# A change to a kernel

A Trainium2 kernel in raw Bass. Each change is traced through the code before it is run; then its result is given, and at the end why.

## The inputs

From the reference program:

~~~python
D_MODEL = 1024
BATCH = 1
SEQ = 256
DEPTH = 1
SC_WIDTH = D_MODEL
CONV_K = 3
GMLP_WIDTH = D_MODEL
GMLP_GROUPS = 8
GMLP_GROUP_DIM = GMLP_WIDTH // GMLP_GROUPS
CHUNK = 128
N_EXPERTS = 32
TOP_K = 4
D_FF = D_MODEL
SWIGLU_LIMIT = 7.0
SWIGLU_ALPHA = 1.702
MOE_BLOCK = 256
NORM_EPS = 1e-6
D_IN = 3 * SC_WIDTH + 2 * GMLP_WIDTH + 2 * D_MODEL
kernel_name = "hybrid_conv_gmlp_moe_adaln_trunk"
_drawn_inputs = setup_inputs
def setup_inputs(seed: int = 0) -> dict:
    key = jax.random.key(seed)
    ks = jax.random.split(key, 19)
    def nrm(k, shape, std):
        return jax.random.normal(k, shape, jnp.float32) * std
    return {
        "x": nrm(ks[0], (BATCH, SEQ, D_MODEL), 1.0),
        "c": nrm(ks[1], (BATCH, D_MODEL), 1.0),
        "w_ada": nrm(ks[2], (DEPTH, D_MODEL, 6 * D_MODEL), 0.5 * D_MODEL ** -0.5),
        "b_ada": nrm(ks[3], (DEPTH, 6 * D_MODEL), 0.1),
        "norm_mix_g": 1.0 + nrm(ks[4], (DEPTH, D_MODEL), 0.05),
        "w_in": nrm(ks[5], (DEPTH, D_MODEL, D_IN), D_MODEL ** -0.5),
        "conv_w": nrm(ks[6], (DEPTH, CONV_K, SC_WIDTH), CONV_K ** -0.5),
        "w_spatial": nrm(ks[7], (DEPTH, GMLP_GROUPS, CHUNK, CHUNK), CHUNK ** -0.5),
        "b_spatial": 1.0 + nrm(ks[8], (DEPTH, GMLP_GROUPS, CHUNK), 0.1),
        "ln_v_g": 1.0 + nrm(ks[9], (DEPTH, GMLP_WIDTH), 0.05),
        "w_out": nrm(ks[10], (DEPTH, D_MODEL, D_MODEL), D_MODEL ** -0.5),
        "norm_ffn_g": 1.0 + nrm(ks[11], (DEPTH, D_MODEL), 0.05),
        "router_w": nrm(ks[12], (DEPTH, D_MODEL, N_EXPERTS), D_MODEL ** -0.5),
        "router_b": nrm(ks[13], (DEPTH, N_EXPERTS), 0.01),
        "w_gate_up": nrm(ks[14], (DEPTH, N_EXPERTS, D_MODEL, 2 * D_FF), D_MODEL ** -0.5),
        "b_gate_up": nrm(ks[15], (DEPTH, N_EXPERTS, 2 * D_FF), 0.02),
        "w_down": nrm(ks[16], (DEPTH, N_EXPERTS, D_FF, D_MODEL), D_FF ** -0.5),
        "b_down": nrm(ks[17], (DEPTH, N_EXPERTS, D_MODEL), 0.02),
        "final_norm_g": 1.0 + nrm(ks[18], (D_MODEL,), 0.05),
    }
def setup_inputs(seed=0):
    import zlib
    import numpy as np
    out = dict(_drawn_inputs(seed))
    spreads = {}
    factors = {'b_spatial': 3.601, 'ln_v_g': 6.097, 'router_b': 11.754, 'b_gate_up': 8.0, 'b_down': 8.0}
    for name, (base, spread) in spreads.items():
        noise = np.random.default_rng([zlib.crc32(name.encode()), seed]).standard_normal(out[name].shape)
        drawn = base * np.exp(spread * noise) if base else spread * noise
        out[name] = __import__('jax').numpy.asarray(drawn.astype(out[name].dtype))
    for name, factor in factors.items():
        out[name] = (out[name] * factor).astype(out[name].dtype)
    return out
~~~

## The kernel

This version passes the check below. Parts that the changes do not touch are left out, as marked.

~~~python
import concourse.bass as bass
from concourse import mybir
from contextlib import ExitStack
def hybrid_trunk(nc, x_in, c_in, w_ada, b_ada, norm_mix_g, w_in, conv_w, w_spatial, b_spatial, ln_v_g,
                 w_out, norm_ffn_g, router_w, router_b, w_gate_up, b_gate_up, w_down, b_down,
                 final_norm_g, out):
    f32, i32, u32 = mybir.dt.float32, mybir.dt.int32, mybir.dt.uint32
    ALU, ACT, AX = mybir.AluOpType, mybir.ActivationFunctionType, mybir.AxisListType
    ds = bass.ds
    P = 128
    DEPTH, D, D_IN = w_in.shape
    T = x_in.shape[1]
    E = router_w.shape[2]
    FF = w_down.shape[2]
    NG = w_spatial.shape[1]
    TOP_K = 4
    LIMIT, ALPHA, EPS = 7.0, 1.702, 1e-6
    TA = T // P
# ... lines 19 to 26 stand in the diff
    SECTIONS = [SC_C, SC_X, SC_B, GATE_A, U_, GATE_B]
    NS = len(SECTIONS)
    UW = KT * HALF
    RING = 8
# ... lines 31 to 39 left out
    with ctx:
        def sb(name, shape, dt=f32):
            return ctx.enter_context(nc.sbuf_tensor(name, shape, dt))
        def sem(name):
            return ctx.enter_context(nc.semaphore(name))
        W = sb("W", [P, SLOTS * UW])
        x_sb = sb("x_sb", [P, TA, D])
        HV = sb("HV", [P, TA, D])
        hT = sb("hT", [P, KT, T])
        mT = sb("mT", [P, KT, T])
        mod = sb("mod", [P, 3, HALF])
        EW = sb("EW", [P, 3 * HALF])
        b_gu = sb("b_gu", [P, HALF])
        ident = sb("ident", [P, P])
        iota = sb("iota", [P, CAP])
        pos = sb("pos", [P, TA, E])
        wts = sb("wts", [P, TA, E])
        cols = sb("cols", [P, 5 * KT])
        stat = sb("stat", [P, 64])
        rounds = sb("rounds", [1, E], i32)
# ... lines 60 to 65 left out
        ws_nat = tmp[:, 0:D].rearrange("p (g s) -> p g s", g=NG)
        bs_all = tmp[:, 3 * D:4 * D].rearrange("p (g t) -> p g t", g=NG)
        wsT = tmp[:, 4 * D:5 * D].rearrange("p (g t) -> p g t", g=NG)
        lng = tmp[:, 5 * D:6 * D]
# ... lines 70 to 76 stand in the diff
        rb = late[:, 7 * P + E:7 * P + 2 * E]
        cT = late[:, 7 * P + 2 * E:7 * P + 2 * E + KT]
# ... lines 79 to 83 left out
        rows = EW[0:5 * KT, HALF:HALF + P]
# ... lines 85 to 92 left out
        topi = mod[:, 0, 12 * E + 16:12 * E + 32].bitcast(u32).rearrange("p (a j) -> p a j", a=TA)
        topf = mod[:, 0, 12 * E + 32:12 * E + 48].rearrange("p (a j) -> p a j", a=TA)
# ... lines 95 to 119 stand in the diff
        s_x = sem("s_x"); s_rows = sem("s_rows"); s_bada = sem("s_bada"); s_gffn = sem("s_gffn")
        s_ws = sem("s_ws"); s_bs = sem("s_bs"); s_lng = sem("s_lng"); s_rw = sem("s_rw")
        s_bgu = sem("s_bgu"); s_bdn = sem("s_bdn"); s_gfin = sem("s_gfin"); s_out = sem("s_out")
# ... lines 123 to 129 stand in the diff
        xnT_done = sem("xnT_done"); rowsT_done = sem("rowsT_done"); cols_ready = sem("cols_ready")
# ... lines 131 to 133 left out
        wsT_done = sem("wsT_done"); wsT_ready = sem("wsT_ready")
# ... lines 135 to 140 left out
        mix_done = sem("mix_done"); gm_done = sem("gm_done"); gm_sb = sem("gm_sb")
        x2_ready = sem("x2_ready"); x2_sq = sem("x2_sq"); x2_var = sem("x2_var"); x2_std = sem("x2_std")
        fs_row = sem("fs_row"); fs_done = sem("fs_done"); fh_done = sem("fh_done")
        h2_ready = sem("h2_ready"); h2T_done = sem("h2T_done"); h2T_act = sem("h2T_act"); h2T_dve = sem("h2T_dve")
# ... lines 145 to 151 stand in the diff
        s_down = [sem(f"s_down{q}") for q in range(4)]
        s_ready = sem("s_ready"); sw_ready = sem("sw_ready"); sel_ready = sem("sel_ready")
        gathered = sem("gathered"); hg_ready = sem("hg_ready"); hTg_done = sem("hTg_done")
        hTg_ready = sem("hTg_ready"); gate_done = sem("gate_done"); gmin_ready = sem("gmin_ready")
        sig_ready = sem("sig_ready"); gs_ready = sem("gs_ready"); swT_done = sem("swT_done")
# ... lines 157 to 168 stand in the diff
        in_v = w_in[0].rearrange("(k p) n -> p k n", p=P)
# ... lines 170 to 181 left out
            return act_order.index((h, s, b)) + 1
# ... lines 183 to 188 stand in the diff
                if kind == "ada":
                    src = ada_v[h, :, :, 4 * HALF * s:4 * HALF * (s + 1)]
                    dst = slot(n % RING).rearrange("p (k n) -> p k n", k=2)
                else:
                    c0 = (s * D if kind == "in" else 0) + h * HALF
                    src = (in_v if kind == "in" else out_v)[:, :, c0:c0 + HALF]
                    dst = slot(n % RING).rearrange("p (k n) -> p k n", k=KT)
# ... lines 196 to 203 left out
            def load_down(e, qs):
                for q in qs:
                    sp.dma_start(w_half(DOWN_SLOT, slice(2 * q, 2 * q + 2)),
                                 dn_v[e, q, :, :, :]).then_inc(s_down[q], 16)
            sp.wait_ge(unit_used, NU - RING + 4)
            load_gate_up(0, 0)
            sp.wait_ge(m_ready, NH * NH)
            load_down(0, (0, 1, 2))
# ... lines 212 to 218 stand in the diff
            with sp.Fori(1, E // 2) as i:
                for r in range(2):
                    e = 2 * i + r
                    sp.wait_ge(passed, e - 1)
                    load_gate_up(e, r)
                    sp.wait_ge(passed, e)
# ... lines 225 to 232 left out
        def _(pool):
            done = [0]
            def one(ins, signal):
                ins.then_inc(pool_step, 1)
                done[0] += 1
                pool.wait_ge(pool_step, done[0])
                if signal is not None:
                    pool.nop().then_inc(signal, 1)
            G_ = nc.gpsimd
            one(G_.memset(ident[:, :], 0.0), None)
            one(G_.affine_select(out=ident[:, :], in_=ident[:, :], compare_op=ALU.not_equal, fill=1.0,
                                 base=0, pattern=[[-1, P]], channel_multiplier=1), c_ident)
# ... lines 245 to 247 left out
            one(G_.affine_select(out=ws_nat, in_=ws_nat, compare_op=ALU.is_ge, fill=0.0,
                                 base=0, pattern=[[0, NG], [-1, P]], channel_multiplier=1), ws_masked)
            one(G_.memset(below, 1.0), None)
# ... lines 251 to 277 stand in the diff
            gf = norm_ffn_g[0].rearrange("(j n) -> j n", j=NH)
            for j in range(NH):
                act.dma_start(gffn[32 * j:32 * j + 32, :], gf[j].partition_broadcast(32)).then_inc(s_gffn, 16)
            act.dma_start(rw, router_w[0].rearrange("(k p) e -> p k e", p=P)).then_inc(s_rw, 16)
            act.dma_start(rb, router_b[0].partition_broadcast(P)).then_inc(s_rw, 16)
            act.dma_start(b_gu[:, :], b_gate_up[0].rearrange("e (j n) -> (e j) n", j=4)).then_inc(s_bgu, 16)
            act.wait_ge(s_x, 16)
# ... lines 285 to 345 left out
            for b in (2, 3):
                A(hT[:, 2 * b:2 * b + 2, :], B[b][:, :].rearrange("p (k t) -> p k t", t=T), ACT.Copy).then_inc(h2T_act, 1)
            act.wait_ge(top_ready, 1)
            for a in range(TA):
                A(topw[:, a, :], top[:, a, 0:TOP_K], ACT.Exp, bias=negm[:, a:a + 1],
                  accum_out=esum[:, a:a + 1]).then_inc(exp_done, 1)
# ... lines 352 to 401 stand in the diff
                    act.wait_ge(x3_var, a + 1)
                    A(stat[:, STD3 + a:STD3 + a + 1], stat[:, VAR3 + a:VAR3 + a + 1], ACT.Sqrt).then_inc(x3_std, 1)
        @block.vector
        def _(dve):
            V = nc.vector
            steps = [0]
            def step(ins):
                steps[0] += 1
                ins.then_inc(dve_step, 1)
                dve.wait_ge(dve_step, steps[0])
            dve.wait_ge(x_sq, TA)
            V.tensor_scalar(stat[:, VAR:VAR + TA], stat[:, SS:SS + TA], 1.0 / D, EPS, ALU.mult, ALU.add).then_inc(x_var, 1)
            dve.wait_ge(x_std, 1)
            step(V.reciprocal(stat[:, RST:RST + TA], stat[:, STD:STD + TA]))
            for a in range(TA):
                V.tensor_scalar(HV[:, a, :], x_sb[:, a, :], stat[:, RST + a:RST + a + 1], None, ALU.mult).then_inc(xn_ready, 1)
            dve.wait_ge(rowsT_done, 1)
# ... lines 419 to 427 stand in the diff
                dve.wait_ge(ada_done, i + 1)
                V.tensor_tensor(mod[:, i, :], B[7][:, :], mod[:, i, :], ALU.add).then_inc(mod_ready, 1)
# ... lines 430 to 434 left out
            V.scalar_tensor_tensor(scm.rearrange("p (j q) -> p j q", j=NH), mt[:, 2:4, :, 0], 1.0,
                                   cols[:, 0:KT].rearrange("p (j q) -> p j q", j=NH), ALU.add, ALU.mult).then_inc(scale_ready, 1)
            dve.wait_ge(scale_ready, 1)
            dve.wait_ge(xnT_done, 1)
# ... lines 439 to 444 stand in the diff
            dve.wait_ge(v_sq, TA)
            V.tensor_scalar(stat[:, VVAR:VVAR + TA], stat[:, VSS:VSS + TA], 1.0 / D, EPS, ALU.mult, ALU.add).then_inc(v_var, 1)
# ... lines 447 to 549 left out
            for a in range(TA):
                V.tensor_reduce(wts[:, a, :], oh[:, a].rearrange("p j e -> p e j"), AX.X, ALU.add).then_inc(wts_ready, 1)
            dve.wait_ge(rank_done, 1)
# ... lines 553 to 642 stand in the diff
            expert(E - 2, 0)
            expert(E - 1, 1, last=True)
            for n in range(TA * NH):
                a, h = n // NH, n % NH
                cs = slice(h * HALF, (h + 1) * HALF)
                dve.wait_ge(y_all, 1)
# ... lines 649 to 652 left out
            for a in range(TA):
# ... lines 654 to 660 left out
                for h in range(NH):
                    cs = slice(h * HALF, (h + 1) * HALF)
                    V.scalar_tensor_tensor(x_sb[:, a, cs], x_sb[:, a, cs], stat[:, RST3 + a:RST3 + a + 1],
                                           slot(GATE_SLOT[0])[:, cs], ALU.mult, ALU.mult).then_inc(o_ready, 1)
        @block.tensor
        def _(pe):
            M = nc.tensor.matmul
            TR = nc.tensor.transpose
            def arrived(n):
                pe.wait_ge(s_slot[n % RING], 16 * (n // RING + 1))
# ... lines 671 to 680 stand in the diff
                    c = T * (k % 2) + P * a
                    t = TR(B[k // 2][:, c:c + P], HV[:, a, k * P:(k + 1) * P], ident[:, :])
            t.then_inc(xnT_done, 1)
            def modulation(i):
# ... lines 685 to 700 left out
                pe.nop().then_inc(ada_done, 1)
            modulation(0)
            pe.wait_ge(mod_ready, 1)
            for q in range(QW):
                t = TR(B[7][:, P * q:P * q + P], mod[:, 0, P * q:P * q + P], ident[:, :])
# ... lines 706 to 712 stand in the diff
# ... lines 713 to 715 left out
                for a in range(TA):
                    for k in range(KT):
                        t = M(B[4 + 2 * h + a][:, :], hT[:, k, a * P:(a + 1) * P], w[:, k, :], start=(k == 0), stop=(k == KT - 1))
# ... lines 719 to 724 stand in the diff
# ... lines 725 to 732 left out
            for h in range(NH):
                for i, s in enumerate(SECTIONS):
                    n = unit_no[("in", s, h)]
                    arrived(n)
# ... lines 737 to 742 stand in the diff
# ... lines 743 to 756 left out
# ... lines 757 to 769 stand in the diff
# ... lines 770 to 776 left out
                pe.nop().then_inc(unit_used, 1)
# ... lines 778 to 789 stand in the diff
                for a in range(TA):
                    c = T * (k % 2) + P * a
# ... lines 792 to 809 left out
            M(B[6][:, E:2 * E], ones, mask[:, 0, :], start=False, stop=True)
            M(B[6][:, 2 * E:3 * E], ones, mask[:, 0, :], start=True, stop=False)
# ... lines 812 to 828 stand in the diff
            t.then_inc(wT_done, 1)
            pe.wait_ge(wT_ready, 1)
# ... lines 831 to 835 left out
            pe.wait_ge(hg_ready, 1)
# ... lines 837 to 936 stand in the diff
# ... lines 937 to 952 left out
~~~

## The check

Each version is built for the chip and then run in the instruction-level simulator with its race detector on. The run must end, and the outputs must be finite and agree with the reference within bounds. A version can fail by a data race, a semaphore race, a deadlock, NaN or inf, wrong values, a read of memory that it has not written, or a refusal by the build. The simulator fills memory that was never written with NaN and refuses most reads of bytes that still belong to an earlier tile.

## Change 1, to the kernel above

~~~diff
--- before.py
+++ after.py
@@ -19,8 +19,12 @@
     KT = D // P
     HALF = 512
     NH = D // HALF
-    CAP = 64
+    CAP = 32
     MAXR = T // CAP
+    NQ = P // CAP
+    QC = D // NQ
+    KQ = QC // P
+    ALL_ROUNDS = T * TOP_K // CAP + E
     QW = HALF // P
     assert DEPTH == 1 and T == 2 * P and D == 2 * HALF and FF == D and NG == KT and E == 32
     SC_X, SC_B, SC_C, U_, V_, GATE_A, GATE_B = range(7)
@@ -70,7 +74,6 @@
         late = tmp[:, 6 * D:8 * D]
         below = late[:, 0:P]
         ones = late[:, P:2 * P]
-        first = late[:, 2 * P:3 * P]
         rw = late[:, 3 * P:3 * P + KT * E].rearrange("p (k e) -> p k e", k=KT)
         cond = late[:, 5 * P:5 * P + KT * 32].rearrange("p (k r) -> p k r", k=KT)
         stack = late[:, 7 * P:7 * P + E]
@@ -95,25 +98,21 @@
         topw = mod[:, 0, 12 * E + 48:12 * E + 56].rearrange("p (a j) -> p a j", a=TA)
         negm = mod[:, 0, 12 * E + 56:12 * E + 58]
         esum = mod[:, 0, 12 * E + 58:12 * E + 60]
-        cnt = [mod[0:1, 0, 12 * E + 64:13 * E + 64], mod[0:1, 0, 13 * E + 64:14 * E + 64]]
+        over = mod[0:1, 0, 0:E * (MAXR - 1)].rearrange("p (e m) -> p e m", e=E)
+        nover = mod[0:1, 0, E * (MAXR - 1):E * MAXR]
         def w_half(n, rows_):
             return slot(n, 2).rearrange("p (k n) -> p k n", k=KT)[:, rows_, :]
         GATE_SLOT, UP_SLOT, DOWN_SLOT = (4, 0), (6, 2), 8
         work = mT[:, :, :].rearrange("p k t -> p (k t)")
         S = work[:, 0:256].rearrange("p (a s) -> p a s", a=TA)
         Sw = work[:, 256:512].rearrange("p (a s) -> p a s", a=TA)
-        SwT = [work[:, 512 + 256 * r:768 + 256 * r] for r in range(2)]
-        hg = work[:, 1024:1536]
-        hTg = work[:, 1536:2048].rearrange("p (q s) -> p q s", q=QW)
-        work2 = hT[:, :, :].rearrange("p k t -> p (k t)")
-        sel = [work2[:, 256 * r:256 * (r + 1)].rearrange("p (j s) -> p j s", j=4) for r in range(2)]
-        actT = work2[:, 512:1024].rearrange("p (q s) -> p q s", q=QW)
-        y = work2[:, 1024:1536]
-        yx = work2[:, 1536:2048]
-        hTx = mod[:, 0, :].rearrange("p (q s) -> p q s", q=QW)
-        SwTx = mod[:, 1, 0:256]
-        kept = mod[:, 1, 256:256 + P]
-        gs, sg, ua = EW[:, 0:HALF], EW[:, HALF:2 * HALF], EW[:, 2 * HALF:3 * HALF]
+        SwT = work[:, 512:512 + T]
+        hg = work[:, 768:768 + QC]
+        hTg = work[:, 1024:1024 + QC].rearrange("p (q s) -> p q s", q=KQ)
+        actT = work[:, 1280:1280 + QC].rearrange("p (q s) -> p q s", q=KQ)
+        sel = [work[:, 1536 + P * r:1536 + P * (r + 1)].rearrange("p (j s) -> p j s", j=4) for r in range(2)]
+        y = hT[:, :, :].rearrange("p k t -> p (k t)")[:, 0:D]
+        gs, sg, ua = EW[:, 0:QC], EW[:, HALF:HALF + QC], EW[:, 2 * HALF:2 * HALF + QC]
         B = [ctx.enter_context(nc.psum_tensor(f"B{n}", [P, HALF], f32)) for n in range(8)]
         Yb = [[B[2 * a + g] for g in range(NH)] for a in range(TA)]
         G, Ub, Db, Xb = B[4], B[5], B[6], B[7]
@@ -123,7 +122,7 @@
         s_slot = [sem(f"s_slot{n}") for n in range(RING)]
         unit_used = sem("unit_used")
         c_ident = sem("c_ident"); c_iota = sem("c_iota"); c_late = sem("c_late"); pool_step = sem("pool_step")
-        ws_masked = sem("ws_masked"); first_kept = sem("first_kept")
+        ws_masked = sem("ws_masked")
         dve_step = sem("dve_step")
         act_step = sem("act_step")
         x_sq = sem("x_sq"); x_var = sem("x_var"); x_std = sem("x_std"); xn_ready = sem("xn_ready")
@@ -145,7 +144,7 @@
         part_done = sem("part_done"); part_ready = sem("part_ready"); lg_done = sem("lg_done")
         top_ready = sem("top_ready"); exp_done = sem("exp_done"); mask_ready = sem("mask_ready")
         wts_ready = sem("wts_ready"); rank_done = sem("rank_done"); wT_done = sem("wT_done")
-        wT_ready = sem("wT_ready"); table_ready = sem("table_ready"); y_zero = sem("y_zero")
+        wT_ready = sem("wT_ready"); table_ready = sem("table_ready"); y_zero = sem("y_zero"); pos_moved = sem("pos_moved"); over_ready = sem("over_ready")
         y_open = sem("y_open")
         s_gate = [[sem(f"s_gate{r}{q}") for q in range(4)] for r in range(2)]
         s_up = [[sem(f"s_up{r}{q}") for q in range(4)] for r in range(2)]
@@ -157,12 +156,6 @@
         swT_ready = sem("swT_ready"); up_done = sem("up_done"); clip_done = sem("clip_done")
         act_ready = sem("act_ready"); actT_done = sem("actT_done"); actT_ready = sem("actT_ready")
         down_done = sem("down_done"); y_ready = sem("y_ready"); passed = sem("passed")
-        x_s = sem("x_s"); x_gath = sem("x_gath"); x_hg = sem("x_hg")
-        x_hTd = sem("x_hTd"); x_hT = sem("x_hT"); x_sw = sem("x_sw"); x_gate = sem("x_gate")
-        x_gmin = sem("x_gmin"); x_sig = sem("x_sig"); x_gs = sem("x_gs"); x_up = sem("x_up")
-        x_clip = sem("x_clip"); x_act = sem("x_act"); x_actTd = sem("x_actTd"); x_actT = sem("x_actT")
-        x_down = sem("x_down"); x_y = sem("x_y"); x_swTd = sem("x_swTd"); x_swT = sem("x_swT")
-        x_end = sem("x_end")
         y_all = sem("y_all"); gf_done = sem("gf_done"); gf_sb = sem("gf_sb"); x3_ready = sem("x3_ready")
         x3_sq = sem("x3_sq"); x3_var = sem("x3_var"); x3_std = sem("x3_std"); o_ready = sem("o_ready")
         ada_v = w_ada[0].rearrange("(q k p) n -> q p k n", k=2, p=P)
@@ -183,6 +176,13 @@
         block = ctx.enter_context(nc.Block())
         @block.sync
         def _(sp):
+            sp.dma_start(x_sb[:, :, :], x_in[0].rearrange("(a p) n -> p a n", p=P)).then_inc(s_x, 16)
+            sp.dma_start(rows[0:KT, :], norm_mix_g[0].rearrange("(k p) -> k p", p=P)).then_inc(s_rows, 16)
+            sp.dma_start(rows[KT:4 * KT, :], conv_w[0].rearrange("j (k p) -> (j k) p", p=P)).then_inc(s_rows, 16)
+            sp.dma_start(rows[4 * KT:5 * KT, :], c_in[0].rearrange("(k p) -> k p", p=P)).then_inc(s_rows, 16)
+            ba = b_ada[0].rearrange("(i j n) -> j i n", i=3, j=4)
+            for j in range(4):
+                sp.dma_start(mod[32 * j:32 * j + 32, :, :], ba[j].partition_broadcast(32)).then_inc(s_bada, 16)
             for n, (kind, s, h) in enumerate(units):
                 if n >= RING:
                     sp.wait_ge(unit_used, n - RING + 1)
@@ -212,7 +212,6 @@
             sp.wait_ge(unit_used, NU)
             load_gate_up(1, 1)
             sp.wait_ge(table_ready, 1)
-            sp.wait_ge(first_kept, 1)
             load_down(0, (3,))
             sp.wait_ge(passed, 1)
             load_down(1, range(4))
@@ -251,27 +250,19 @@
             one(G_.affine_select(out=below, in_=below, compare_op=ALU.is_gt, fill=0.0,
                                  base=0, pattern=[[1, P]], channel_multiplier=-1), None)
             one(G_.memset(ones, 1.0), None)
-            one(G_.memset(first, 0.0), None)
             one(G_.memset(stack, 0.0), None)
             for j in range(4):
                 v = stack[32 * j:32 * j + 32, :]
                 one(G_.affine_select(out=v, in_=v, compare_op=ALU.not_equal, fill=1.0,
-                                     base=0, pattern=[[-1, E]], channel_multiplier=1), None)
-                one(G_.memset(first[32 * j:32 * j + 1, :], 1.0), c_late if j == 3 else None)
+                                     base=0, pattern=[[-1, E]], channel_multiplier=1), c_late if j == 3 else None)
             pool.wait_ge(lg_done, 1)
             one(G_.memset(y, 0.0), y_zero)
-            one(G_.memset(SwT[1], 0.0), y_zero)
-            one(G_.tensor_copy(kept, first), first_kept)
+            one(G_.memset(SwT, 0.0), y_zero)
+            pool.nop().then_inc(y_ready, NQ)
+            pool.nop().then_inc(swT_ready, 1)
         @block.scalar
         def _(act):
             A = nc.scalar.activation
-            act.dma_start(x_sb[:, :, :], x_in[0].rearrange("(a p) n -> p a n", p=P)).then_inc(s_x, 16)
-            act.dma_start(rows[0:KT, :], norm_mix_g[0].rearrange("(k p) -> k p", p=P)).then_inc(s_rows, 16)
-            act.dma_start(rows[KT:4 * KT, :], conv_w[0].rearrange("j (k p) -> (j k) p", p=P)).then_inc(s_rows, 16)
-            act.dma_start(rows[4 * KT:5 * KT, :], c_in[0].rearrange("(k p) -> k p", p=P)).then_inc(s_rows, 16)
-            ba = b_ada[0].rearrange("(i j n) -> j i n", i=3, j=4)
-            for j in range(4):
-                act.dma_start(mod[32 * j:32 * j + 32, :, :], ba[j].partition_broadcast(32)).then_inc(s_bada, 16)
             act.dma_start(ws_nat, w_spatial[0].rearrange("g t s -> t g s")).then_inc(s_ws, 16)
             act.dma_start(bs_all, b_spatial[0].partition_broadcast(P)).then_inc(s_bs, 16)
             act.dma_start(lng, ln_v_g[0].partition_broadcast(P)).then_inc(s_lng, 16)
@@ -352,50 +343,43 @@
             act.wait_ge(wT_done, 1)
             A(wT, B[7][0:E, 0:T], ACT.Copy).then_inc(wT_ready, 1)
             act.wait_ge(gathered, 1)
-            A(hg, Db[:, :], ACT.Copy).then_inc(hg_ready, 1)
-            nx = act.alloc_register("act_rounds")
-            act.reg_mov(nx, 0)
-            def expert(e, r, last=False):
-                act.wait_ge(gmin_ready, e + 1)
+            A(hg, Db[:, 0:QC], ACT.Copy).then_inc(hg_ready, 1)
+            rnd = act.alloc_register("act_round")
+            act.reg_mov(rnd, 0)
+            def one_round(last=False):
+                n = act.snap(rnd, min_val=0, max_val=ALL_ROUNDS)
+                act.wait_ge(gmin_ready, n + 1)
                 A(sg, gs, ACT.Sigmoid, scale=ALPHA).then_inc(sig_ready, 1)
-                act.wait_ge(swT_done, e + 1)
-                A(SwT[r], Xb[:, 0:T], ACT.Copy).then_inc(swT_ready, 1)
                 if not last:
-                    act.wait_ge(gathered, e + 2)
-                    A(hg, Db[:, :], ACT.Copy).then_inc(hg_ready, 1)
-                act.wait_ge(actT_done, e + 1)
-                A(actT, Xb[:, :].rearrange("p (q s) -> p q s", q=QW), ACT.Copy).then_inc(actT_ready, 1)
-                act.wait_ge(down_done, e + 1)
-                A(y, Db[:, :], ACT.Copy).then_inc(y_ready, 1)
+                    act.wait_ge(gathered, n + 2)
+                    A(hg, Db[:, 0:QC], ACT.Copy).then_inc(hg_ready, 1)
+                act.wait_ge(actT_done, n + 1)
+                A(actT, Xb[:, 0:QC].rearrange("p (q s) -> p q s", q=KQ), ACT.Copy).then_inc(actT_ready, 1)
+                act.wait_ge(swT_done, n + 1)
+                A(SwT, Ub[:, 0:T], ACT.Copy).then_inc(swT_ready, 1)
+                act.wait_ge(down_done, n + 1)
+                for g in range(NQ // 2):
+                    A(y[CAP * g:CAP * g + CAP, QC * g:QC * g + QC], Db[CAP * g:CAP * g + CAP, 0:QC], ACT.Copy).then_inc(y_ready, 1)
+                act.reg_add(rnd, rnd, 1)
+            def expert(e, last=False):
                 more = act.value_load(rounds[0:1, ds(e, 1)], min_val=0, max_val=MAXR - 1)
                 with act.If(more > 0):
                     with act.Fori(0, more):
-                        n = act.snap(nx, min_val=0, max_val=(MAXR - 1) * E)
-                        act.wait_ge(x_gath, n + 1)
-                        A(hg, Xb[:, :], ACT.Copy).then_inc(x_hg, 1)
-                        act.wait_ge(x_gmin, n + 1)
-                        A(sg, gs, ACT.Sigmoid, scale=ALPHA).then_inc(x_sig, 1)
-                        act.wait_ge(x_actTd, n + 1)
-                        A(actT, Xb[:, :].rearrange("p (q s) -> p q s", q=QW), ACT.Copy).then_inc(x_actT, 1)
-                        act.wait_ge(x_swTd, n + 1)
-                        A(SwTx, Xb[:, 0:T], ACT.Copy).then_inc(x_swT, 1)
-                        act.wait_ge(x_down, n + 1)
-                        A(yx, Db[:, :], ACT.Copy).then_inc(x_y, 1)
-                        act.wait_ge(x_end, n + 1)
-                        act.reg_add(nx, nx, 1)
+                        one_round()
+                one_round(last)
             act.wait_ge(table_ready, 1)
             with act.Fori(0, E // 2 - 1) as i:
                 for r in range(2):
-                    expert(2 * i + r, r)
-            expert(E - 2, 0)
-            expert(E - 1, 1, last=True)
+                    expert(2 * i + r)
+            expert(E - 2)
+            expert(E - 1, last=True)
             for h in range(NH):
                 act.wait_ge(gf_done, h + 1)
                 A(HV[:, 0, h * HALF:(h + 1) * HALF], B[4 + h][:, :], ACT.Copy).then_inc(gf_sb, 1)
             for n in range(TA * NH):
                 act.wait_ge(x3_ready, n + 1)
                 a, h = n // NH, n % NH
-                A(sg if n % 2 else gs, x_sb[:, a, h * HALF:(h + 1) * HALF], ACT.Square,
+                A(EW[:, HALF * (n % 2):HALF * (n % 2) + HALF], x_sb[:, a, h * HALF:(h + 1) * HALF], ACT.Square,
                   accum_out=stat[:, SS3 + 2 * a + h:SS3 + 2 * a + h + 1]).then_inc(x3_sq, 1)
                 act.wait_ge(x3_sq, n + 1)
                 if n % NH == NH - 1:
@@ -419,9 +403,6 @@
             V.tensor_copy(cols[:, :], B[6][:, 0:5 * KT]).then_inc(cols_ready, 1)
             dve.wait_ge(silu_done, 1)
             V.tensor_copy(cond, cT.unsqueeze(2).broadcast_to([P, KT, 32])).then_inc(cond_ready, 1)
-            dve.wait_ge(wsT_done, 1)
-            for b in range(2):
-                V.tensor_copy(wsT[:, 4 * b:4 * b + 4, :], B[4 + b][:, :].rearrange("p (g t) -> p g t", t=P)).then_inc(wsT_ready, 1)
             def add_bias(i):
                 if i == 0:
                     dve.wait_ge(s_bada, 64)
@@ -439,6 +420,9 @@
             for k in range(KT // 2):
                 V.tensor_scalar(hT[:, k, :], B[k // 2][:, T * (k % 2):T * (k % 2) + T],
                                 scm[:, k:k + 1], shm[:, k:k + 1], ALU.mult, ALU.add).then_inc(hT_dve, 1)
+            dve.wait_ge(wsT_done, 1)
+            for b in range(2):
+                V.tensor_copy(wsT[:, 4 * b:4 * b + 4, :], B[2 + b][:, :].rearrange("p (g t) -> p g t", t=P)).then_inc(wsT_ready, 1)
             dve.wait_ge(v_gelu, TA * NH)
             step(V.tensor_tensor(stat[:, NMU:NMU + TA], stat[:, VS:VS + 4:2], stat[:, VS + 1:VS + 4:2], ALU.add))
             V.tensor_scalar(stat[:, NMU:NMU + TA], stat[:, NMU:NMU + TA], -1.0 / D, None, ALU.mult).then_inc(v_mu, 1)
@@ -553,90 +537,64 @@
             step(V.scalar_tensor_tensor(pos[:, :, :], B[6][:, 0:TA * E].rearrange("p (a e) -> p a e", a=TA), 1.0, mask, ALU.add, ALU.mult))
             step(V.tensor_scalar(pos[:, :, :], pos[:, :, :], -1.0, None, ALU.add))
             dve.wait_ge(wts_ready, TA)
-            def select(e, dst, signal):
-                for a in range(TA):
-                    o = dst[:, a, :].rearrange("p (g s) -> p g s", g=NH)
-                    V.tensor_scalar(o, iota[:, :].unsqueeze(1).broadcast_to([P, NH, CAP]),
-                                    pos[:, a, ds(e, 1)], None, ALU.is_equal).then_inc(signal, 1)
-            def select_weighted(e, signal):
-                for a in range(TA):
-                    o = Sw[:, a, :].rearrange("p (g s) -> p g s", g=NH)
-                    V.tensor_scalar(o, iota[:, :].unsqueeze(1).broadcast_to([P, NH, CAP]),
-                                    pos[:, a, ds(e, 1)], wts[:, a, ds(e, 1)], ALU.is_equal, ALU.mult).then_inc(signal, 1)
+            def select(e):
+                for a in range(TA):
+                    V.tensor_scalar(S[:, a, :].rearrange("p (g s) -> p g s", g=NQ), iota[:, :].unsqueeze(1).broadcast_to([P, NQ, CAP]),
+                                    pos[:, a, ds(e, 1)], None, ALU.is_equal).then_inc(s_ready, 1)
+            def select_weighted(e):
+                for a in range(TA):
+                    V.tensor_scalar(Sw[:, a, :].rearrange("p (g s) -> p g s", g=NQ), iota[:, :].unsqueeze(1).broadcast_to([P, NQ, CAP]),
+                                    pos[:, a, ds(e, 1)], wts[:, a, ds(e, 1)], ALU.is_equal, ALU.mult).then_inc(sw_ready, 1)
             def select_bias(e, r):
                 V.tensor_copy(sel[r], ident[:, ds(4 * e, 4)].unsqueeze(2).broadcast_to([P, 4, CAP])).then_inc(sel_ready, 1)
-            select(0, S, s_ready)
-            select_weighted(0, sw_ready)
+            dve.wait_ge(c_iota, 1)
+            dve.wait_ge(c_ident, 1)
+            select(0)
+            step(V.scalar_tensor_tensor(over, B[6][0:1, TA * E:TA * E + E].unsqueeze(2).broadcast_to([1, E, MAXR - 1]), 1.0 / CAP,
+                                        iota[0:1, 1:MAXR].unsqueeze(1).broadcast_to([1, E, MAXR - 1]), ALU.mult, ALU.is_gt))
+            step(V.tensor_reduce(nover, over, AX.X, ALU.add))
+            V.tensor_copy(rounds[:, :], nover).then_inc(table_ready, 1)
+            select_weighted(0)
             select_bias(0, 0)
-            top_cnt = B[6][0:1, TA * E:TA * E + E]
-            step(V.tensor_scalar(cnt[0], top_cnt, float(CAP), None, ALU.is_gt))
-            src = 0
-            for m in range(2, MAXR):
-                o = cnt[1 - src] if m < MAXR - 1 else rounds[:, :]
-                ins = V.scalar_tensor_tensor(o, top_cnt, float(CAP * m), cnt[src], ALU.is_gt, ALU.add)
-                if m < MAXR - 1:
-                    step(ins)
-                else:
-                    ins.then_inc(table_ready, 1)
-                src = 1 - src
             dve.wait_ge(hTg_done, 1)
-            V.tensor_copy(hTg, G[:, :].rearrange("p (q s) -> p q s", q=QW)).then_inc(hTg_ready, 1)
-            nx = dve.alloc_register("dve_rounds")
-            dve.reg_mov(nx, 0)
+            V.tensor_copy(hTg, G[:, 0:QC].rearrange("p (q s) -> p q s", q=KQ)).then_inc(hTg_ready, 1)
+            rnd = dve.alloc_register("dve_round")
+            dve.reg_mov(rnd, 0)
             dve.wait_ge(table_ready, 1)
+            def one_round(e, r, follower, last=False):
+                n = dve.snap(rnd, min_val=0, max_val=ALL_ROUNDS)
+                if not last:
+                    dve.wait_ge(sw_ready, TA * n + TA)
+                    V.tensor_scalar(pos[:, :, ds(e, 1)], pos[:, :, ds(e, 1)], -float(CAP), None, ALU.add).then_inc(pos_moved, 1)
+                    dve.wait_ge(gathered, n + 1)
+                    dve.wait_ge(pos_moved, n + 1)
+                    select(follower)
+                dve.wait_ge(gate_done, n + 1)
+                V.tensor_scalar(gs, G[:, 0:QC], LIMIT, None, ALU.min).then_inc(gmin_ready, 1)
+                dve.wait_ge(sig_ready, n + 1)
+                V.tensor_tensor(gs, gs, sg, ALU.mult).then_inc(gs_ready, 1)
+                dve.wait_ge(up_done, n + 1)
+                V.tensor_scalar(ua, Ub[:, 0:QC], LIMIT, -LIMIT, ALU.min, ALU.max).then_inc(clip_done, 1)
+                dve.wait_ge(gs_ready, n + 1)
+                dve.wait_ge(clip_done, n + 1)
+                V.scalar_tensor_tensor(ua, ua, 1.0, gs, ALU.add, ALU.mult).then_inc(act_ready, 1)
+                if not last:
+                    dve.wait_ge(hTg_done, n + 2)
+                    V.tensor_copy(hTg, G[:, 0:QC].rearrange("p (q s) -> p q s", q=KQ)).then_inc(hTg_ready, 1)
+                    dve.wait_ge(swT_done, n + 1)
+                    select_weighted(follower)
+                    if follower is not e:
+                        select_bias(follower, 1 - r)
+                dve.wait_ge(down_done, n + 1)
+                for g in range(NQ // 2, NQ):
+                    V.tensor_copy(y[CAP * g:CAP * g + CAP, QC * g:QC * g + QC], Db[CAP * g:CAP * g + CAP, 0:QC]).then_inc(y_ready, 1)
+                dve.reg_add(rnd, rnd, 1)
             def expert(e, r, last=False):
-                if not last:
-                    dve.wait_ge(gathered, e + 1)
-                    select(e + 1, S, s_ready)
-                dve.wait_ge(gate_done, e + 1)
-                V.tensor_scalar(gs, G[:, :], LIMIT, None, ALU.min).then_inc(gmin_ready, 1)
-                if not last:
-                    dve.wait_ge(swT_done, e + 1)
-                    select_weighted(e + 1, sw_ready)
-                    select_bias(e + 1, 1 - r)
-                dve.wait_ge(sig_ready, e + 1)
-                V.tensor_tensor(gs, gs, sg, ALU.mult).then_inc(gs_ready, 1)
-                dve.wait_ge(up_done, e + 1)
-                hw = HALF // 2
-                for c in range(2):
-                    V.tensor_scalar(ua[:, c * hw:(c + 1) * hw], Ub[:, c * hw:(c + 1) * hw], LIMIT, -LIMIT, ALU.min, ALU.max).then_inc(clip_done, 1)
-                dve.wait_ge(gs_ready, e + 1)
-                for c in range(2):
-                    cs = slice(c * hw, (c + 1) * hw)
-                    dve.wait_ge(clip_done, 2 * e + 1 + c)
-                    V.scalar_tensor_tensor(ua[:, cs], ua[:, cs], 1.0, gs[:, cs], ALU.add, ALU.mult).then_inc(act_ready, 1)
-                if not last:
-                    dve.wait_ge(hTg_done, e + 2)
-                    V.tensor_copy(hTg, G[:, :].rearrange("p (q s) -> p q s", q=QW)).then_inc(hTg_ready, 1)
                 more = dve.value_load(rounds[0:1, ds(e, 1)], min_val=0, max_val=MAXR - 1)
                 with dve.If(more > 0):
                     with dve.Fori(0, more):
-                        n = dve.snap(nx, min_val=0, max_val=(MAXR - 1) * E)
-                        dve.wait_ge(gathered, e + (1 if last else 2))
-                        V.tensor_scalar(pos[:, :, ds(e, 1)], pos[:, :, ds(e, 1)], -float(CAP), None, ALU.add).then_inc(x_clip, 1)
-                        dve.wait_ge(x_clip, 2 * n + 1)
-                        for a in range(TA):
-                            o = S[:, a, :].rearrange("p (g s) -> p g s", g=NH)
-                            V.tensor_scalar(o, iota[:, :].unsqueeze(1).broadcast_to([P, NH, CAP]),
-                                            pos[:, a, ds(e, 1)], None, ALU.is_equal).then_inc(x_s, 1)
-                        dve.wait_ge(x_gath, n + 1)
-                        for a in range(TA):
-                            o = S[:, a, :].rearrange("p (g s) -> p g s", g=NH)
-                            V.tensor_scalar(o, iota[:, :].unsqueeze(1).broadcast_to([P, NH, CAP]),
-                                            pos[:, a, ds(e, 1)], wts[:, a, ds(e, 1)], ALU.is_equal, ALU.mult).then_inc(x_sw, 1)
-                        dve.wait_ge(x_hTd, n + 1)
-                        V.tensor_copy(hTx, Xb[:, :].rearrange("p (q s) -> p q s", q=QW)).then_inc(x_hT, 1)
-                        dve.wait_ge(x_gate, n + 1)
-                        V.tensor_scalar(gs, G[:, :], LIMIT, None, ALU.min).then_inc(x_gmin, 1)
-                        dve.wait_ge(x_sig, n + 1)
-                        V.tensor_tensor(gs, gs, sg, ALU.mult).then_inc(x_gs, 1)
-                        dve.wait_ge(x_up, n + 1)
-                        V.tensor_scalar(ua, Ub[:, :], LIMIT, -LIMIT, ALU.min, ALU.max).then_inc(x_clip, 1)
-                        dve.wait_ge(x_gs, n + 1)
-                        dve.wait_ge(x_clip, 2 * n + 2)
-                        V.scalar_tensor_tensor(ua, ua, 1.0, gs, ALU.add, ALU.mult).then_inc(x_act, 1)
-                        dve.wait_ge(x_end, n + 1)
-                        dve.reg_add(nx, nx, 1)
+                        one_round(e, r, e)
+                one_round(e, r, e + 1, last)
             with dve.Fori(0, E // 2 - 1) as i:
                 for r in range(2):
                     expert(2 * i + r, r)
@@ -671,10 +629,6 @@
             pe.wait_ge(c_ident, 1)
             pe.wait_ge(s_rows, 48)
             TR(B[6][:, 0:5 * KT], rows, ident[0:5 * KT, 0:5 * KT]).then_inc(rowsT_done, 1)
-            pe.wait_ge(ws_masked, 1)
-            for g in range(NG):
-                t = TR(B[4 + g // 4][:, P * (g % 4):P * (g % 4) + P], ws_nat[:, g, :], ident[:, :])
-            t.then_inc(wsT_done, 1)
             pe.wait_ge(xn_ready, TA)
             for k in range(KT):
                 for a in range(TA):
@@ -706,7 +660,6 @@
             t.then_inc(modT_done, 1)
             pe.wait_ge(hT_dve, KT // 2)
             pe.wait_ge(hT_act, KT // 2)
-            pe.wait_ge(wsT_ready, 2)
             for h in range(NH):
                 n = unit_no[("in", V_, h)]
                 arrived(n)
@@ -719,6 +672,10 @@
                     t.then_inc(v_done, 1)
                 pe.wait_ge(v_done, TA * (h + 1))
                 pe.nop().then_inc(unit_used, 1)
+            pe.wait_ge(ws_masked, 1)
+            for g in range(NG):
+                t = TR(B[2 + g // 4][:, P * (g % 4):P * (g % 4) + P], ws_nat[:, g, :], ident[:, :])
+            t.then_inc(wsT_done, 1)
             def spatial(c):
                 if c == 0:
                     pe.wait_ge(v_ready, TA)
@@ -737,6 +694,8 @@
                     w = slot(n % RING).rearrange("p (k n) -> p k n", k=KT)
                     for b in range(2):
                         m = 2 * (NS * h + i) + b
+                        if m == 2:
+                            pe.wait_ge(wsT_ready, 2)
                         if m >= 4 and m < 6:
                             pe.wait_ge(v_gelu, m - 3)
                         if m >= 6:
@@ -757,13 +716,15 @@
                     pe.wait_ge(sec_done, 2 * (NS * h + i) + 2)
                     pe.nop().then_inc(unit_used, 1)
                 modulation(1 + h)
+            def spread(dst, i, j, signal):
+                M(dst[:, :], ident[:, 32 * j:32 * j + 1].broadcast_to([P, P]), mod[:, i, :], start=True, stop=True).then_inc(signal, 1)
             pe.wait_ge(c_late, 1)
             pe.wait_ge(mod_ready, 2)
             pe.wait_ge(sec_act, act_bank(NH - 1, GATE_B, 1))
             pe.wait_ge(sec_dve, dve_bank(NH - 1, SC_B, 1))
             pe.wait_ge(sp_used, NG // 2)
             for j in range(NH):
-                M(B[4 + j][:, :], first[32 * j:32 * j + 32, :], mod[32 * j:32 * j + 32, 1, :], start=True, stop=True).then_inc(gm_done, 1)
+                spread(B[4 + j], 1, j, gm_done)
             pe.wait_ge(m_ready, NH * NH)
             for h in range(NH):
                 n = unit_no[("out", 0, h)]
@@ -778,12 +739,10 @@
                 if h == 0:
                     pe.wait_ge(fs_row, 1)
                     for j in range(NH):
-                        M(B[6 + j][:, :], first[32 * j:32 * j + 32, :], mod[32 * j:32 * j + 32, 2, :], start=True, stop=True).then_inc(fs_done, 1)
+                        spread(B[6 + j], 2, j, fs_done)
                     pe.wait_ge(gm_sb, NH)
                     for j in range(NH):
-                        p0 = 32 * (2 + j)
-                        M(B[4 + j][:, :], first[p0:p0 + 32, :], mod[p0:p0 + 32, 1, :], start=True, stop=True,
-                          tile_position=(p0, 0)).then_inc(fh_done, 1)
+                        spread(B[4 + j], 1, 2 + j, fh_done)
             pe.wait_ge(x2_ready, TA * NH)
             for k in range(KT):
                 pe.wait_ge(h2_ready, TA if k < KT // 2 else TA * NH)
@@ -812,17 +771,17 @@
             M(B[6][:, 2 * E:3 * E], ones, mask[:, 1, :], start=False, stop=True).then_inc(rank_done, 1)
             pe.wait_ge(table_ready, 1)
             pe.wait_ge(s_ready, TA)
-            def gather(dst, signal):
-                for a in range(TA):
-                    for g in range(NH):
-                        t = M(dst[CAP * g:CAP * g + CAP, :], S[:, a, CAP * g:CAP * g + CAP], HV[:, a, g * HALF:(g + 1) * HALF],
+            def gather():
+                for a in range(TA):
+                    for g in range(NQ):
+                        t = M(Db[CAP * g:CAP * g + CAP, 0:QC], S[:, a, CAP * g:CAP * g + CAP], HV[:, a, g * QC:(g + 1) * QC],
                               start=(a == 0), stop=(a == TA - 1))
-                t.then_inc(signal, 1)
+                t.then_inc(gathered, 1)
             def turn(dst, src, signal):
-                for q in range(QW):
+                for q in range(KQ):
                     t = TR(dst[:, P * q:P * q + P], src[:, P * q:P * q + P], ident[:, :])
                 t.then_inc(signal, 1)
-            gather(Db, gathered)
+            gather()
             pe.wait_ge(wts_ready, TA)
             for a in range(TA):
                 t = TR(B[7][0:E, a * P:(a + 1) * P], wts[:, a, :], ident[:, :])
@@ -837,100 +796,73 @@
             turn(G, hg, hTg_done)
             pe.wait_ge(y_zero, 2)
             pe.wait_ge(s_bgu, 16)
-            nx = pe.alloc_register("pe_rounds")
-            pe.reg_mov(nx, 0)
-            def project(dst, hsrc, r, w0, j0, sems, count):
-                for g in range(NH):
-                    M(dst[CAP * g:CAP * g + CAP, :], sel[r][:, j0 + g, :], b_gu[:, :], start=True, stop=False)
+            rnd = pe.alloc_register("pe_round")
+            pe.reg_mov(rnd, 0)
+            def stream(dst, src, w0, arrived_, count, first):
                 for k in range(KT):
-                    if k % 2 == 0 and sems is not None:
-                        pe.wait_ge(sems[k // 2], count)
-                    for g in range(NH):
-                        t = M(dst[CAP * g:CAP * g + CAP, :], hsrc[:, k % QW, CAP * (k // QW):CAP * (k // QW) + CAP],
-                              w_half(w0, k)[:, g * HALF:(g + 1) * HALF], start=False, stop=(k == KT - 1))
+                    if k % 2 == 0:
+                        pe.wait_ge(arrived_[k // 2], count)
+                    for g in range(NQ):
+                        t = M(dst[CAP * g:CAP * g + CAP, 0:QC], src[:, k % KQ, CAP * (k // KQ):CAP * (k // KQ) + CAP],
+                              w_half(w0, k)[:, g * QC:(g + 1) * QC], start=(first and k == 0), stop=(k == KT - 1))
                 return t
-            def down(count):
-                for k in range(KT):
-                    if k % 2 == 0 and count is not None:
-                        pe.wait_ge(s_down[k // 2], count)
-                    for g in range(NH):
-                        t = M(Db[CAP * g:CAP * g + CAP, :], actT[:, k % QW, CAP * (k // QW):CAP * (k // QW) + CAP],
-                              w_half(DOWN_SLOT, k)[:, g * HALF:(g + 1) * HALF], start=(k == 0), stop=(k == KT - 1))
+            def bias(dst, r, j0):
+                for g in range(NQ):
+                    M(dst[CAP * g:CAP * g + CAP, 0:QC], sel[r][:, j0 + g // 2, :], b_gu[:, QC * (g % 2):QC * (g % 2) + QC],
+                      start=True, stop=False)
+            def scatter(a):
+                for h in range(NH):
+                    t = M(Yb[a][h][:, :], SwT[:, a * P:(a + 1) * P], y[:, h * HALF:(h + 1) * HALF],
+                          start=False, stop=True, skip_group_check=True)
                 return t
-            def scatter(yt, st):
-                for a in range(TA):
-                    for g in range(NH):
-                        t = M(Yb[a][g][:, :], st[CAP * g:CAP * g + CAP, a * P:(a + 1) * P], yt[CAP * g:CAP * g + CAP, :],
-                              start=False, stop=True, skip_group_check=True)
-                return t
+            def one_round(e, r, uses, last=False):
+                n = pe.snap(rnd, min_val=0, max_val=ALL_ROUNDS)
+                pe.wait_ge(sel_ready, e + 1)
+                pe.wait_ge(hTg_ready, n + 1)
+                bias(G, r, 0)
+                stream(G, hTg, GATE_SLOT[r], s_gate[r], 16 * uses, False).then_inc(gate_done, 1)
+                pe.wait_ge(swT_ready, n + 1)
+                bias(Ub, r, 2)
+                stream(Ub, hTg, UP_SLOT[r], s_up[r], 16 * uses, False).then_inc(up_done, 1)
+                pe.wait_ge(y_ready, NQ * n + NQ)
+                if not last:
+                    pe.wait_ge(s_ready, TA * n + 2 * TA)
+                    gather()
+                scatter(0)
+                pe.wait_ge(act_ready, n + 1)
+                turn(Xb, ua, actT_done)
+                if not last:
+                    pe.wait_ge(hg_ready, n + 2)
+                    turn(G, hg, hTg_done)
+                scatter(1)
+                pe.wait_ge(sw_ready, TA * n + TA)
+                for a in range(TA):
+                    t = TR(Ub[:, a * P:(a + 1) * P], Sw[:, a, :], ident[:, :])
+                t.then_inc(swT_done, 1)
+                pe.wait_ge(actT_ready, n + 1)
+                stream(Db, actT, DOWN_SLOT, s_down, 16 * (e + 1), True).then_inc(down_done, 1)
+                pe.reg_add(rnd, rnd, 1)
+                return n
             def expert(e, r, uses, last=False):
-                pe.wait_ge(hTg_ready, e + 1)
-                pe.wait_ge(sel_ready, e + 1)
-                project(G, hTg, r, GATE_SLOT[r], 0, s_gate[r], 16 * uses).then_inc(gate_done, 1)
-                pe.wait_ge(sw_ready, TA * (e + 1))
-                pe.wait_ge(actT_ready, e)
-                for a in range(TA):
-                    t = TR(Xb[:, a * P:(a + 1) * P], Sw[:, a, :], ident[:, :])
-                t.then_inc(swT_done, 1)
-                pe.wait_ge(y_ready, e)
-                pe.wait_ge(swT_ready, e)
-                scatter(y, SwT[1 - r])
-                pe.wait_ge(act_ready, 2 * e)
-                project(Ub, hTg, r, UP_SLOT[r], 2, s_up[r], 16 * uses).then_inc(up_done, 1)
-                if not last:
-                    pe.wait_ge(s_ready, TA * (e + 2))
-                    gather(Db, gathered)
-                pe.wait_ge(swT_ready, e + 1)
-                for q in range(QW):
-                    if q % 2 == 0:
-                        pe.wait_ge(act_ready, 2 * e + q // 2 + 1)
-                    t = TR(Xb[:, P * q:P * q + P], ua[:, P * q:P * q + P], ident[:, :])
-                t.then_inc(actT_done, 1)
-                if not last:
-                    pe.wait_ge(hg_ready, e + 2)
-                    turn(G, hg, hTg_done)
-                pe.wait_ge(actT_ready, e + 1)
-                down(16 * (e + 1)).then_inc(down_done, 1)
                 more = pe.value_load(rounds[0:1, ds(e, 1)], min_val=0, max_val=MAXR - 1)
                 with pe.If(more > 0):
                     with pe.Fori(0, more):
-                        n = pe.snap(nx, min_val=0, max_val=(MAXR - 1) * E)
-                        pe.wait_ge(y_ready, e + 1)
-                        if not last:
-                            pe.wait_ge(hTg_ready, e + 2)
-                        pe.wait_ge(x_s, TA * n + TA)
-                        gather(Xb, x_gath)
-                        pe.wait_ge(x_hg, n + 1)
-                        turn(Xb, hg, x_hTd)
-                        pe.wait_ge(x_hT, n + 1)
-                        project(G, hTx, r, GATE_SLOT[r], 0, None, 0).then_inc(x_gate, 1)
-                        project(Ub, hTx, r, UP_SLOT[r], 2, None, 0).then_inc(x_up, 1)
-                        pe.wait_ge(x_act, n + 1)
-                        turn(Xb, ua, x_actTd)
-                        pe.wait_ge(x_actT, n + 1)
-                        pe.wait_ge(x_sw, TA * n + TA)
-                        for a in range(TA):
-                            t = TR(Xb[:, a * P:(a + 1) * P], S[:, a, :], ident[:, :])
-                        t.then_inc(x_swTd, 1)
-                        down(None).then_inc(x_down, 1)
-                        pe.wait_ge(x_swT, n + 1)
-                        pe.wait_ge(x_y, n + 1)
-                        scatter(yx, SwTx).then_inc(x_end, 1)
-                        pe.reg_add(nx, nx, 1)
-                pe.wait_ge(down_done, e + 1)
+                        one_round(e, r, uses)
+                n = one_round(e, r, uses, last)
+                pe.wait_ge(down_done, n + 1)
                 pe.nop().then_inc(passed, 1)
             with pe.Fori(0, E // 2 - 1) as i:
                 for r in range(2):
                     expert(2 * i + r, r, i + 1)
             expert(E - 2, 0, E // 2)
             expert(E - 1, 1, E // 2, last=True)
+            n = pe.snap(rnd, min_val=0, max_val=ALL_ROUNDS)
+            pe.wait_ge(swT_ready, n + 1)
             for j in range(NH):
-                p0 = 32 * (2 + j)
-                M(B[4 + j][:, :], kept[p0:p0 + 32, :], mod[p0:p0 + 32, 2, :], start=True, stop=True,
-                  tile_position=(p0, 0)).then_inc(gf_done, 1)
-            pe.wait_ge(y_ready, E)
-            pe.wait_ge(swT_ready, E)
-            scatter(y, SwT[1]).then_inc(y_all, 1)
+                spread(B[4 + j], 2, 2 + j, gf_done)
+            pe.wait_ge(y_ready, NQ * n + NQ)
+            scatter(0)
+            scatter(1).then_inc(y_all, 1)
 _INS = ["x", "c", "w_ada", "b_ada", "norm_mix_g", "w_in", "conv_w", "w_spatial", "b_spatial", "ln_v_g",
         "w_out", "norm_ffn_g", "router_w", "router_b", "w_gate_up", "b_gate_up", "w_down", "b_down",
         "final_norm_g"]
~~~

### Trace

1. Hunks in order.
 - Constants: CAP 64→32, so MAXR=8, NQ=4, QC=256, KQ=2, ALL_ROUNDS=64.
 - Views: `first`, `kept`, `cnt`, `hTx`, `SwTx`, `yx` go; `over`/`nover` enter `mod` row 0; `SwT`, `hg`, `hTg`, `actT`, `sel` sit in mT; `y` is hT 0:1024.
 - Semaphores: `first_kept` and x_* go; `pos_moved`, `over_ready` appear.
 - SP takes the x, rows and b_ada loads and drops the `first_kept` wait.
 - Pool zeroes y and SwT, then credits `y_ready` by 4 and `swT_ready` by 1.
 - ACT, DVE and PE run one `one_round` body for every round, counted by a register.
 - wsT transposes move from B4/B5 to B2/B3, after V.
 - Row broadcasts use `spread`.

2. Layout in mT (2048 floats): S 0:256, Sw 256:512, SwT 512:768, hg 768:1024, hTg 1024:1280, actT 1280:1536, sel 1536:1792. No overlap. EW holds gs 0:256, sg 512:768, ua 1024:1280. Nothing collides.

3. Does the packing compute the right product? `gather` puts slots on rows 32g and columns g*256..+256. `turn` places hidden index g*256+128q+p at hTg[p,q,32g+s]. `stream` reads `src[:, k % KQ, CAP * (k // KQ)...]`: k=0 gives q 0, rows 0:32; k=3 gives q 1, rows 32:64; k=7 gives q 1, rows 96:128, hidden 3*256+128=896=7*128. Output group g takes weight columns 256g. Bias uses `sel[r][:, j0 + g // 2, :]` and b_gu columns 256*(g%2); for g=3 that is half 1, second quarter. Correct.

4. y is block diagonal: rows 32g hold only columns 256g..+256, and the rest stays zero from the Pool memset. `scatter` contracts over all 128 rows, so columns h*512 collect groups 2h and 2h+1 only. Correct.

5. Rounds table: `over` = cnt/32 > m for m=1..7, `nover` sums it. cnt=32 gives 0 extra, 33 gives 1, 256 gives 7. It writes `mod[0:1,0,0:256]`, where the routing scratch appears to live; DVE has already waited `rank_done` and `wts_ready` TA and stepped the pos operations, so the routing reads that the printed lines name are finished. The count in B[6] is read before `table_ready`, and PE waits for that before gathering into Db=B[6]. Closed.

6. Counts at n=0. Preload: gathered 1, hg_ready 1, hTg_ready 1, s_ready 2, sw_ready 2, sel_ready 1, y_ready 4, swT_ready 1. PE waits hTg_ready 1, then swT_ready 1, y_ready 4, s_ready 4. DVE has waited sw_ready 2, moved pos, waited gathered 1 and pos_moved 1, and selected to reach 4. PE gathers (gathered 2), ACT copies hg (hg_ready 2), PE turns G (hTg_done 2), DVE copies hTg. DVE reaches act_ready 1 before it needs hTg_done 2. PE then waits sw_ready 2, emits swT_done 1, ACT emits swT_ready 2. down_done 1 releases two ACT and two DVE y copies: y_ready 8. Round 1 asks 4*1+4=8.

7. Middle trip n=10: y_ready 44 asked, 4+40 available; s_ready 24 asked, 2+22 available once the select of that round is done. Last trip with R rounds: after `reg_add` the new snap is R, `swT_ready` reaches R+1 and `y_ready` 4R+4; both final waits match. Every y_ready wait needs all possible earlier increments, so no mixture from Pool, ACT and DVE can meet it early. No cycle appears.

8. Is `n` returned by `one_round` still the old value after `reg_add(rnd, rnd, 1)`? The wait `down_done, n + 1` would hang if it tracked the register. It comes from `pe.snap(rnd...)`, the form that makes a register a value, so it is taken as the value at the snap.

9. Buffer reuse. Db: gather follows y_ready, down follows hg_ready. Ub: Sw transposes follow act_ready, hence the clip; the next bias follows swT_ready n+2. G: turned after act_ready, hence after the min. Xb: next turn follows actT_ready. SwT is overwritten only after swT_done, emitted behind both scatters. y is overwritten after down_done, behind both scatters. TensorE matmuls complete in program order according to the Trainium skill's TensorE page, so these hold.

10. The y evacuation has ACT reading Db quadrants 0 and 1 while DVE reads 2 and 3. Is that a bank conflict? The Trainium skill's PSUM page records different quadrants of one bank as running clean; 32g starts are exactly quadrant boundaries.

11. pos: moved by -32 after Sw of the same round is written; `select(follower)` and the later weighted select see the moved column. For a new expert the move touches only the old column. `follower is not e` is false for the passed e itself and true for e+1, so `sel_ready` advances once per expert, matching e+1.

12. wsT: B2/B3 were read by `hT_act`, awaited before V; V uses B4..B7. PE waits `wsT_ready` at m==2, before those banks would be rewritten under the order the guards suggest. DVE reaches the copies without needing later PE work. Whether omitted ACT lines reuse ws_nat earlier is not printed.

13. `spread` uses a step-0 column of ident over K=128, picking row 32j of mod; the other rows are finite and multiplied by zero. Rows 64: of mod[:,2] come from `add_bias(2)`, older on DVE than fs_row's operation. `first` is gone, so load_down quarter 3 over `late` needs only table_ready, behind the rank matmuls.

14. Operand legality: outputs at partition 96 with M=32 have no `tile_position`, whereas the removed row-tile matmuls at 64 and 96 named one. The skill's TensorE page lists 96 as a legal column tile, following the output's start. Builder inference for it is not shown. `nop().then_inc(y_ready, NQ)` adds 4; the Trainium skill's overview gives compute semaphores steps of 1, so a refusal is conceivable.

15. Forecast: no certain fault in data, counts or banks. The riskiest new access is the shared y/Db evacuation by two engines, closed by `y_ready, NQ * n + NQ` and the quadrant split. The residual risk is a build refusal from step 14. A pass is expected.

Verdict before the run: it passes the check (chance of passing: 70 in 100).

### Result

The version passed the check.

## Why change 1 passed

A near version failed with a data race:

~~~text
RaceCondition: Single-core race (core 0)
WRITE(pos) without proper synchronization with prior op READ(pos) which is DVE instruction #125, but this WRITE is only synchronized with DVE instructions through #124.
Prior Instruction I-981 : DVE TensorScalarPtr out=[dt.float32@mT_set+256:[[2048, 128], [1, 128]]] in=[dt.float32@iota_set:[[32, 128], [0, 4], [1, 32]], dt.float32@pos_set:[[64, 128], [1, 1]], dt.float32@wts_set:[[64, 128], [1, 1]]] op0=AluOpType.is_equal reverse0=False op1=AluOpType.mult reverse1=False apply_transpose=False is_tensor_scalar_addr=False is_scalar_tensor_tensor=False is_tensor_tensor_scan=False negate_second_output=False  update:S[sw_ready]++1
[cut]
~~~

From that version to this one:

~~~diff
--- before.py
+++ after.py
@@ -565,4 +565,5 @@
                 n = dve.snap(rnd, min_val=0, max_val=ALL_ROUNDS)
                 if not last:
+                    dve.wait_ge(sw_ready, TA * n + TA)
                     V.tensor_scalar(pos[:, :, ds(e, 1)], pos[:, :, ds(e, 1)], -float(CAP), None, ALU.add).then_inc(pos_moved, 1)
                     dve.wait_ge(gathered, n + 1)
@@ -856,9 +857,9 @@
             expert(E - 2, 0, E // 2)
             expert(E - 1, 1, E // 2, last=True)
+            n = pe.snap(rnd, min_val=0, max_val=ALL_ROUNDS)
+            pe.wait_ge(swT_ready, n + 1)
             for j in range(NH):
                 spread(B[4 + j], 2, 2 + j, gf_done)
-            n = pe.snap(rnd, min_val=0, max_val=ALL_ROUNDS)
             pe.wait_ge(y_ready, NQ * n + NQ)
-            pe.wait_ge(swT_ready, n + 1)
             scatter(0)
             scatter(1).then_inc(y_all, 1)
~~~

The easiest place to break is the in-place shift of `pos`. `select_weighted` reads `pos[:, a, ds(e, 1)]` as a scalar operand on the same engine that then subtracts `CAP` from that column.

The line that keeps this right is `dve.wait_ge(sw_ready, TA * n + TA)`. At round n, `sw_ready` can have reached 2 + 2n, exactly the value asked, so every earlier weighted select must have completed.

The near version lacks that wait. Its message names the prior read: output `mT_set+256` is Sw for a=0, with `pos_set` and `wts_set` as scalars, DVE #125. The write was covered only through #124. That fits round 0, where `table_ready` covers the work before `select_weighted(0)`. Later rounds are no better: `down_done` n follows PE's wait for `sw_ready` 2n, not 2n+2.

The deciding rule comes from the message: DVE issue order alone does not order the write after the read. The Trainium skill's VectorE page measures the read-after-write case, not this order.

The earlier kernel shifted `pos` only after `up_done` for expert e, which PE raised after waiting `sw_ready` at `TA * (e + 1)`.

The trace in hindsight. Step 6 comes nearest to the deciding line: "DVE has waited sw_ready 2, moved pos". Step 11 repeats the order, "after Sw of the same round is written", without quoting the wait or asking what happens without it; step 15 then ranks the Db evacuation as riskiest.

Step 9 leaves out the last `spread` into B[5], the bank `SwT` is copied from; `pe.wait_ge(swT_ready, n + 1)` before it closes that.

Step 8 rests on a reading of `snap`, step 12 on left-out lines, and step 14 on builder behaviour. The pass settles the first and last for this build and the simulator; a chip run is not shown.

To carry over. When a change updates in place a column that the same VectorE queue has just read as a scalar operand, look for a completion wait whose count covers the last such read in the first and later rounds.
